# A change to a kernel

A Trainium2 kernel in Tile. Each change is traced through the code before it is run; then its result is given, and at the end why.

## The inputs

From the reference program:

~~~python
D_MODEL = 1024
BATCH = 1
SEQ = 1024
DEPTH = 2
DEC_BATCH = 8
DEC_SEQ = 8
PAST_LEN = 512
PAGE_SIZE = 128
N_META = 16
N_A_LAYERS = DEPTH // 2
N_B_LAYERS = DEPTH - N_A_LAYERS
H_A = 8
DK_A = D_MODEL // (2 * H_A)
DV_A = D_MODEL // H_A
CHUNK_A = 64
GATE_CAP = 15.0
H_B = 16
DH_B = D_MODEL // H_B
Q_BLOCK = 128
D_FF = -(-8 * D_MODEL // (3 * 256)) * 256
EPS = 1e-6
kernel_name = 'fox_mlstm_yoco_step'
_drawn_inputs = setup_inputs
def setup_inputs(seed: int = 0) -> dict:
    key = jax.random.key(seed)
    ks = jax.random.split(key, 32)
    f32 = jnp.float32
    n_pages = PAST_LEN // PAGE_SIZE
    n_phys = (DEC_BATCH * n_pages * 5) // 4
    HK, HV, HD = H_A * DK_A, H_A * DV_A, H_B * DH_B
    def nrm(k, shape, scale=1.0):
        return jax.random.normal(k, shape, f32) * scale
    def gain(k, shape):
        return 1.0 + 0.05 * jax.random.normal(k, shape, f32)
    page_table = jax.random.permutation(ks[8], n_phys)[:DEC_BATCH * n_pages].reshape(DEC_BATCH, n_pages).astype(jnp.int32)
    return {
        'x_prompt': nrm(ks[0], (BATCH, SEQ, D_MODEL)),
        'x_sample': nrm(ks[1], (DEC_BATCH, DEC_SEQ, D_MODEL)),
        'state_C': nrm(ks[2], (N_A_LAYERS, DEC_BATCH, H_A, DK_A, DV_A), 0.5),
        'state_n': nrm(ks[3], (N_A_LAYERS, DEC_BATCH, H_A, DK_A), 0.5),
        'state_m': nrm(ks[4], (N_A_LAYERS, DEC_BATCH, H_A)),
        'cache_k': nrm(ks[5], (n_phys, PAGE_SIZE, H_B, DH_B)),
        'cache_v': nrm(ks[6], (n_phys, PAGE_SIZE, H_B, DH_B)),
        'cache_logf': jax.nn.log_sigmoid(3.0 + nrm(ks[7], (n_phys, PAGE_SIZE, H_B))),
        'page_table': page_table,
        'meta_tokens': nrm(ks[9], (N_META, D_MODEL)),
        'norm_a': gain(ks[10], (N_A_LAYERS, D_MODEL)),
        'w_in_a': nrm(ks[11], (N_A_LAYERS, D_MODEL, 2 * HK + 2 * HV + 2 * H_A), D_MODEL ** -0.5),
        'b_ig_a': nrm(ks[12], (N_A_LAYERS, H_A), 0.5),
        'b_fg_a': 3.0 + nrm(ks[13], (N_A_LAYERS, H_A), 0.5),
        'mh_norm_a': gain(ks[14], (N_A_LAYERS, H_A, DV_A)),
        'w_out_a': nrm(ks[15], (N_A_LAYERS, HV, D_MODEL), HV ** -0.5),
        'norm_kv': gain(ks[16], (D_MODEL,)),
        'w_kvf': nrm(ks[17], (D_MODEL, 2 * HD + H_B), D_MODEL ** -0.5),
        'b_fg_b': 3.0 + nrm(ks[18], (H_B,), 0.5),
        'k_norm_b': gain(ks[19], (DH_B,)),
        'norm_b': gain(ks[20], (N_B_LAYERS, D_MODEL)),
        'w_qo_b': nrm(ks[21], (N_B_LAYERS, D_MODEL, HD + D_MODEL), D_MODEL ** -0.5),
        'q_norm_b': gain(ks[22], (N_B_LAYERS, DH_B)),
        'w_out_b': nrm(ks[23], (N_B_LAYERS, HD, D_MODEL), HD ** -0.5),
        'norm_ffn': gain(ks[24], (DEPTH, D_MODEL)),
        'w_gate_up': nrm(ks[25], (DEPTH, D_MODEL, 2 * D_FF), D_MODEL ** -0.5),
        'w_down': nrm(ks[26], (DEPTH, D_FF, D_MODEL), D_FF ** -0.5),
        'norm_final': gain(ks[27], (D_MODEL,)),
    }
def setup_inputs(seed=0):
    import zlib
    import numpy as np
    out = dict(_drawn_inputs(seed))
    spreads = {}
    factors = {'cache_logf': 2.945, 'norm_b': 8.0, 'q_norm_b': 8.0}
    for name, (base, spread) in spreads.items():
        noise = np.random.default_rng([zlib.crc32(name.encode()), seed]).standard_normal(out[name].shape)
        drawn = base * np.exp(spread * noise) if base else spread * noise
        out[name] = __import__('jax').numpy.asarray(drawn.astype(out[name].dtype))
    for name, factor in factors.items():
        out[name] = (out[name] * factor).astype(out[name].dtype)
    return out
~~~

## The kernel

This version passes the check below. Parts that the changes do not touch are left out, as marked.

~~~python
from contextlib import ExitStack
import concourse.bass as bass
import concourse.tile as tile
from concourse import mybir
from concourse.masks import make_identity
F32 = mybir.dt.float32
F32R = mybir.dt.float32r
I32 = mybir.dt.int32
AF = mybir.ActivationFunctionType
ALU = mybir.AluOpType
AX = mybir.AxisListType
PSUM = bass.MemoryType.PSUM
DRAM = bass.MemoryType.DRAM
P = 128
D = 1024
KT = D // P
NB, NQ = 8, 8
NS = NB * NQ
NM = 16
SEQ = 1024
# ... lines 21 to 23 left out
TT = [(0, T0)] + [(T0 + P * i, T0 + P * (i + 1)) for i in range(SEQ // P)]
NT = len(TT)
GRP = [(0, 1, 2), (3, 4, 5), (6, 7, 8)]
TS = [(TT[g[0]][0], TT[g[-1]][1]) for g in GRP]
SL = max(b - a for a, b in TS)
HA, DK, DV = 8, 64, 128
HB, DH = 16, 64
DFF = 2816
NF = DFF // P
# ... lines 33 to 42 left out
        cut = lambda t, a=0: t[:, a : a + KT * P].rearrange("p (k n) -> p k n", k=KT)
        flat = [h.rearrange("p k n -> p (k n)") for h in H]
        self.raw = [(cut(slots[0]), cut(slots[1])), (cut(flat[0]), cut(flat[0], KT * P)),
                    (cut(flat[2], 4 * SL), cut(flat[1], 2 * KT * P))]
        self.both = [(cut(slots[2 + i]), cut(slots[6 + i])) for i in range(4)]
    def load(self, x):
        c0 = x % 2 * DFF + x // 2 * 2 * P
        for i, r in enumerate(self.raw[x % 3]):
            self.net.nc.sync.dma_start(r, self.w[:, c0 + i * P : c0 + i * P + P].rearrange("(k p) n -> p k n", p=P))
    def split(self, x, i, to=None):
        self.net.split(self.raw[x % 3][i], *(to or self.both[i]))
    def sums(self, x, to=None):
        r = self.raw[x % 3]
        (a11, a12), (a21, a22) = ((y[:, :4], y[:, 4:]) for y in r)
        (s2, s4), (s3, s1) = ((y[:, :4], y[:, 4:]) for y in to or r)
        tt = self.net.nc.gpsimd.tensor_tensor
        tt(out=s1, in0=a21, in1=a22, op=ALU.add)
        tt(out=s3, in0=a11, in1=a21, op=ALU.subtract)
        tt(out=s2, in0=s1, in1=a11, op=ALU.subtract)
        tt(out=s4, in0=a12, in1=s2, op=ALU.subtract)
    def split_sums(self, x, i, at=None):
        self.net.split((at or self.raw[x % 3])[i], *self.both[2 + i])
# ... lines 65 to 68 left out
        self.net, self.y1, self.y2, self.g, self.sp, self.pp, self.T = net, H[1], H[2], g, sp, pp, Tx
# ... lines 70 to 74 left out
    def root(self):
        net, nc = self.net, self.net.nc
        ps = self.pp.tile([P, 512], F32, name=net.uid("nps"), tag="n")
        nc.tensor.matmul(ps[:, :SL], net.ones, net.sums[2], start=True, stop=True)
        self.r = self.sp.tile([P, SL], F32, name=net.uid("nr"), tag="nr")
        nc.scalar.activation(self.r, ps[:, :SL], AF.Sqrt, scale=1.0 / D, bias=net.eps)
# ... lines 81 to 95 left out
        self.t2 = [net.ny(net.uid("t2")) for z in range(2)]
# ... lines 97 to 115 left out
class Net:
    def __init__(self, ctx, tc, I, O):
        self.ctx, self.tc, self.nc, self.I, self.O = ctx, tc, tc.nc, I, O
        self.n = 0
    def pool(self, name, bufs=1, **kw):
        if kw.get("space") is not DRAM:
            kw.setdefault("reuse_waits", "tile")
        return self.tc.tile_pool(name=name, bufs=bufs, **kw)
    def uid(self, s):
        self.n += 1
        return f"{s}_{self.n}"
    def mm3(self, ps, sh, sl, mh, ml, first, last):
        mm = self.nc.tensor.matmul
        mm(ps, sh, mh, start=first, stop=False)
        mm(ps, sh, ml, start=False, stop=False)
        mm(ps, sl, mh, start=False, stop=last)
# ... lines 132 to 134 left out
        self.dram = self.ctx.enter_context(self.tc.tile_pool(name="scr", bufs=1, space=DRAM))
        self.c = c
        self.ident = c.tile([P, P], F32, name="ident")
        make_identity(nc, self.ident)
        self.ones = c.tile([P, P], F32, name="ones")
        nc.vector.memset(self.ones, 1.0)
        self.eps = c.tile([P, 1], F32, name="eps")
# ... lines 142 to 191 left out
    def split(self, src, hi, lo):
        self.nc.scalar.copy(hi, src)
        self.nc.vector.tensor_tensor(out=lo, in0=src, in1=hi.bitcast(F32), op=ALU.subtract)
# ... lines 195 to 212 left out
        self.X[t] = tuple(
            self.xp.tile([P, KT, n], F32R, name=self.uid(f"x{t}{s}"), tag=f"x{t}{s}") for s in "hl"
        )
# ... lines 216 to 226 left out
    def tm_proj(self, pieces, g, pp, tag, bufs, evac, then=None):
# ... lines 228 to 232 left out
        for i, (t0, t1) in enumerate(TT):
            m = t1 - t0
            ps = pp.tile([P, 512], F32, name=self.uid("tmps"), tag=tag, bufs=bufs)
# ... lines 236 to 242 left out
    def add_sq(self, H, t, m, sp, x):
        nc = self.nc
        t0, t1 = TS[t]
        n = t1 - t0
        if x == 0:
            self.sums[t] = sp.tile([P, SL], F32, name=self.uid("ns"), tag="ns", bufs=2)
            nc.scalar.activation(self.sums[t][:, :n], H[t][:, m], AF.Square)
            return
        sq = sp.tile([P, SL], F32, name=self.uid("nq"), tag="nq", bufs=2)[:, :n]
        nc.scalar.activation(sq, H[t][:, m], AF.Square)
        s = self.sums[t][:, :n]
        (nc.vector if x == KT - 1 else nc.gpsimd).tensor_tensor(out=s, in0=s, in1=sq, op=ALU.add)
    def norm_x(self, H, t, g, sp, pp, inplace=False, psum=False):
        nc = self.nc
        t0, t1 = TS[t]
        n = t1 - t0
        ps = pp.tile([P, 512], F32, name=self.uid("nps"), tag="n")
# ... lines 260 to 286 left out
    def run(self):
        nc, tc, I, O, ctx = self.nc, self.tc, self.I, self.O, self.ctx
        self.consts()
        self.hD = self.dram.tile([P, KT, T], F32, name="hD")
        self.X = {}
        self.wmin = 0
        self.slots = None
        cy, cb = ExitStack(), ExitStack()
        with ExitStack() as c1:
            self.xp = c1.enter_context(self.pool("x"))
            with ExitStack() as c2:
# ... lines 298 to 300 left out
                H = [v[:, : KT * (t1 - t0)].rearrange("p (k n) -> p k n", k=KT) for v, (t0, t1) in zip(vt, TS)]
# ... lines 302 to 307 left out
            H = [hp.tile([P, KT, t1 - t0], F32, name=f"Ht{t}") for t, (t0, t1) in enumerate(TS)]
            self.mlp(H, I["w_out_b"][0], 1)
    def mlp(self, H, w, l, heads=None, cb=None):
        nc = self.nc
        self.sums = {}
        with self.pool(self.uid("nsp")) as sp, self.pool(self.uid("npp"), bufs=2, space=PSUM) as pn:
            self.ny = lambda nm: sp.tile([P, 2, SL], F32, name=nm, tag="ny", bufs=3)
# ... lines 315 to 320 left out
            slots = {x: wp.tile([P, max(self.wmin, KT * P)], F32 if x < 2 else F32R, name=self.uid("slot"))
                     for x in (range(10) if cb else (*range(2, 10), 0, 1))}
            with ExitStack() as c:
# ... lines 324 to 327 left out
                load = lambda e, t: e.dma_start(H[t], self.hD[:, :, TS[t][0] : TS[t][1]])
                ws = []
                for m in range(KT):
                    cut = lambda a: a[:, : KT * P].rearrange("p (k n) -> p k n", k=KT)
                    if cb:
                        raw = wp.tile([P, KT, P], F32, name=self.uid("woraw"), tag="raw", bufs=1) if m < 4 else cut(slots[m % 2])
                    else:
                        raw = cut(slots[1 - m % 2])
# ... lines 336 to 356 left out
                if heads:
                    gate = heads(gp, c.enter_context(self.pool("ghp", bufs=2, space=PSUM)), "gh",
                                 lambda n: sp.tile([P, 2, SL], F32, name=n, tag="ny", bufs=3)[:, 0])
# ... lines 360 to 363 left out
                    while gate(1):
                        pass
                    load(nc.gpsimd, 1)
                    H2 = [2]
                    for t, m in ((0, 3), (1, 0), (1, 1), (0, 4), (1, 2), (0, 5), (1, 3), (0, 6), (1, 4), (0, 7), (1, 5),
                                 (1, 6), (1, 7)):
                        unit(t, m, m)
                        if not gate(2) and H2:
                            load(nc.gpsimd, H2.pop())
                    run = (x for t in range(2) for x in norm(t))
                else:
                    for m in range(KT):
                        unit(0, m, m)
                    run = norm(0)
                    for m in range(KT):
                        unit(1, m, m)
                        next(run, None)
                    for _ in run:
                        pass
                    run = norm(1)
                weights = PairWeights(self, self.I["w_gate_up"][l], slots, H)
                for x, m in enumerate((4, 5, 6, 7, 0, 1, 2, 3) if cb else range(KT)):
# ... lines 386 to 408 stand in the diff
                        nc.gpsimd.dma_start(self.hD[:, :, TS[t][0] : TS[t][1]], H[t])
                        return self.norm_x(H, t, None, sp, pn, psum=t < 2)
                    self.ffn(H, l, weights, norm2, each, after, self.first_values, self.first_weights)
                else:
                    fin = self.final_setup(sp)
                    self.ffn(H, l, weights, norm2, each, None, lambda fp, pp, last: self.final(H, last, fin, sp, (pp, pn)))
def _add(cls):
    def deco(f):
        setattr(cls, f.__name__, f)
        return f
    return deco
@_add(Net)
def load_x(self):
    nc, I = self.nc, self.I
    with self.pool("lx", bufs=2) as lp, self.pool("lxp", bufs=2, space=PSUM) as pp:
        gr = lp.tile([P, D], F32, name="gr", bufs=1)
        nc.scalar.dma_start(gr, I["norm_a"][0].partition_broadcast(P))
        for i, (t0, t1) in enumerate(TT):
# ... lines 427 to 459 left out
def phase_a(self, vt):
    nc, I, O = self.nc, self.I, self.O
# ... lines 462 to 466 left out
    with ExitStack() as c3:
# ... lines 468 to 472 left out
        self.fin = (tm, den, ssq)
# ... lines 474 to 491 left out
        pp = c3.enter_context(self.pool("ppA", bufs=2, space=PSUM))
        self.wpools(c3, 2, 3, side="left")
        self.cache_prep()
        def qk_out():
            for m in range(8):
                wh, wl = self.load_w([w_in[:, m * P : (m + 1) * P]])
# ... lines 498 to 531 left out
        def heads(gp, pp, tag="gh", op=None):
# ... lines 533 to 568 left out
        ps = pp.tile([P, 512], F32, name="csps")
        for n in range(NPG):
            nc.tensor.transpose(ps[:, n * P : n * P + P], lp[:, n].rearrange("p b h -> p (b h)"), self.ident)
        nc.scalar.activation(lt, ps, AF.Copy, scale=-1.0)
# ... lines 573 to 579 left out
    nc, I, O = self.nc, self.I, self.O
    tm, den, ssq = self.fin
    if True:
        bias = kp.tile([P, 16], F32, name="gbias")
# ... lines 584 to 692 left out
    nc, I, O = self.nc, self.I, self.O
# ... lines 694 to 696 left out
        for _ in range(n):
            next(fill, None)
    C = [kp.tile([P, 4, DV + 1], F32, name=f"C{a}") for a in range(3)]
    E = mybir.EngineType
# ... lines 701 to 705 left out
        load = lambda i: self.chunk_load(i, sets[i % 3], *args)
# ... lines 707 to 759 left out
    nc, O = self.nc, self.O
    for a in range(2):
        nc.gpsimd.dma_start(O["p_C"][0, 0, a::2].rearrange("j k v -> k j v"), C[a * 64 : a * 64 + 64, :, :DV])
    ps = pp.tile([P, P], F32, name="nnp", tag="cps")
# ... lines 764 to 770 left out
def chunk_load(self, i, rp, pp, kp, C, v, qkD, eD, wD, tm, eb=None):
    nc = self.nc
    t0, t1 = TT[i]
    L = t1 - t0
# ... lines 775 to 802 left out
    ps = pp.tile([P, 512], F32, name="n0p", tag="sps")
# ... lines 804 to 808 left out
    L = TT[i][1] - TT[i][0]
# ... lines 810 to 817 left out
    L = TT[i][1] - TT[i][0]
# ... lines 819 to 851 left out
        js = slice(2 * z, 2 * z + 2)
        ps = pp.tile([P, 2, DV + 1], F32, name=f"cp{i}{z}", tag="cps")
# ... lines 854 to 865 left out
def chunk_out(self, i, R, rp, pp, kp, C, v, qkD, eD, wD, tm, den, ssq, f, sp=None, exp=None):
    nc = self.nc
    L = TT[i][1] - TT[i][0]
# ... lines 869 to 924 left out
def squares(self, i, rp, v, ssq, junk=None):
    L = TT[i][1] - TT[i][0]
# ... lines 927 to 930 left out
def first_states(self, R, sp, pp, v, wcS, bm, f):
    nc, O = self.nc, self.O
# ... lines 933 to 945 left out
    L = T0
# ... lines 947 to 955 left out
    ps = pp.tile([P, P], F32, name="nnp", tag="cps")
# ... lines 957 to 963 left out
def norm_heads(self, t, v, rp):
# ... lines 965 to 974 left out
    nc.scalar.activation(f, f, AF.Sqrt, scale=1.0 / DV, bias=self.eps)
# ... lines 976 to 978 left out
    for x, i in enumerate(GRP[t]):
        L = TT[i][1] - TT[i][0]
        nc.vector.tensor_tensor(
            out=v(i)[:L, :, :DV], in0=v(i)[:L, :, :DV], in1=f[:L, x, :].unsqueeze(2).broadcast_to([L, HA, DV]),
            op=ALU.mult)
        yield
@_add(Net)
def gate_head(self, t, h, v, og, gp, pp, tag):
    nc = self.nc
    yh, yl = self.X[t] if h else self.new_x(t)
    g0, g1 = TS[t]
    n = g1 - g0
    ps = pp.tile([P, 512], F32, name=self.uid("ghps"), tag=tag)
    for i in GRP[t]:
        t0, t1 = TT[i]
        nc.tensor.transpose(ps[:, t0 - g0 : t1 - g0], v(i)[: t1 - t0, h, :DV], self.ident[: t1 - t0, : t1 - t0])
    y = gp.tile([P, SL], F32, name=self.uid("yg"), tag="yg", bufs=3)
    nc.vector.scalar_tensor_tensor(out=y[:, :n], in0=ps[:, :n], scalar=self.gain[:, G_MH + h : G_MH + h + 1],
                                   in1=og[:, :n], op0=ALU.mult, op1=ALU.mult)
    self.split(y[:, :n], yh[:, h, :], yl[:, h, :])
@_add(Net)
def ffn(self, H, l, weights, norm, each, after, end, early=None):
    nc, I = self.nc, self.I
    E = mybir.EngineType
    fixed = lambda *e: self.tc.manual_schedule(engines={E.PE, *e})
# ... lines 1004 to 1010 stand in the diff
        fs = [fs0[:, x * SL : x * SL + SL] for x in range(3)]
        fs += [flat[0][:, 2048 : 2048 + SL]] + [flat[2][:, a : a + SL] for a in (0, SL, 2 * SL, 3 * SL, 2560)]
        fs += [flat[1][:, a * SL : a * SL + SL] for a in range(5)]
        turn = [0]
# ... lines 1015 to 1021 stand in the diff
        keep = {}
        class Unit:
            def __init__(u, x, a=None):
                u.odd, u.f = x % 2, x // 2 * 2
# ... lines 1026 to 1034 stand in the diff
                                         stop=k == 3 and i == 2, skip_group_check=True)
            def done(u, t, i, o, src):
# ... lines 1037 to 1051 stand in the diff
                    self.mm3(ps, u.a[i][0][:, k], u.a[i][1][:, k], xh[:, k], xl[:, k], k == 0, k == KT - 1)
            def w_out(u, i):
                u.done(0, i, u.own(0, i), u.ps["w", i])
            def m1(u):
                u.product(1, half(u.a[0], 0), half(self.X[1], 0), True)
            def m1_out(u, o=None):
                u.c = place() if o is None else o
                nc.scalar.copy(u.c, u.ps[1])
            def m2(u):
                u.product(1, half(u.a[0], 1), half(self.X[1], 1), False)
            def m2_out(u):
                u.done(1, 0, u.own(1, 0), u.ps[1])
            def m6(u):
                u.product(2, half(u.s[0], 0), Tx[2], True)
            def m6_out(u):
                add(u.c, u.c, u.ps[2])
            def m7(u):
                u.product(3, half(u.s[1], 0), half(self.X[2], 0), True)
            def m7_out(u):
                u.v = place()
                add(u.v, u.c, u.ps[3])
            def m5(u):
                u.product(4, half(u.s[1], 1), Tx[1], True)
            def m5_out(u):
                add(u.v, u.v, u.ps[4])
                u.done(2, 1, u.v, u.v)
            def m4(u):
                u.product(3, half(u.a[1], 1), Tx[4], False)
            def m4_out(u):
                o = place()
                add(o, u.c, u.ps[3])
                u.done(1, 1, o, o)
            def m3(u):
                u.product(4, half(u.s[0], 1), half(self.X[2], 1), False)
# ... lines 1086 to 1129 stand in the diff
            weights.split(1, 0, a1)
            g, u = Unit(0), Unit(1, [a1, weights.parts(1)[0][1]])
            g.w(0, range(5))
            n.root()
            g.w(0, range(5, KT))
            g.w_out(0)
            g.do("m1")
            n.inverse()
            g.do("w1")
            n.scaled()
            g.do("m2")
            n.first()
            u.m1()
# ... lines 1143 to 1145 left out
            u.m2()
            n.third()
            g.m7()
            g.m6()
# ... lines 1150 to 1152 left out
            g.do("m5")
            n.fifth()
            weights.load(2)
            g.do("m4")
            weights.split(1, 1)
            weights.split_sums(1, 1, weights.raw[0])
            g.do("m3")
            u.w_out(0)
            u.m2_out()
            weights.split_sums(1, 0, weights.raw[0])
            u.do("w1", "m6")
            weights.split(2, 0)
            u.do("m7", "m5", "m4")
            weights.split(2, 1)
# ... lines 1167 to 1195 stand in the diff
            w_split(0)
            h_load(3)
            h_load(4)
            u.do("m7", "m5", "m4")
            w_split(1)
            u.do("m3")
            for i in range(2, 5):
                w_load(i)
            steps, acc, pend, hj = iter(()), {}, [], 2
            self.slot = (len(seq) - 4) % 4
# ... lines 1206 to 1230 stand in the diff
                    early(i - len(seq) + 3)
                if i + 2 in hseq:
                    h_split(hj)
# ... lines 1234 to 1247 stand in the diff
                for _ in end(fp, pp, 2):
                    pass
@_add(Net)
def final_setup(self, sp):
    g = sp.tile([P, D], F32, name="gfin")
    self.nc.scalar.dma_start(g, self.I["norm_final"].partition_broadcast(P))
    return g
@_add(Net)
def final(self, H, t, gr, sp, pools):
# ... lines 1257 to 1297 stand in the diff
    nc = self.nc
    self.value_scratch()
    halves = self.vhalves
    for t in range(3):
# ... lines 1302 to 1308 stand in the diff
                self.mm3(ps[:m, :256], xh, xl, wh[:, k % 4, :], wl[:, k % 4, :], k == 0, k == KT - 1)
            nc.scalar.copy(vs[:m, x], ps[:m, :256])
            for _ in range((4, 2, 2)[i] if i < 3 else 99):
                next(norm, None)
        self.value_rows(vs, 3 * t, slice(0, 256))
@_add(Net)
def first_weights(self, z):
    if z == 0:
        self.vhalves = []
    self.vhalves.append(self.load_w([self.I["w_kvf"][z * 512 : (z + 1) * 512, D : D + 256]], G_KV + 4 * z, nk=4))
@_add(Net)
def value_scratch(self):
    scr = lambda n, s: self.dram.tile(s, F32, name=n)
    self.vD = scr("vD", [NP, D])
    self.vsD = scr("vsD", [NS, D])
@_add(Net)
def value_rows(self, t, i0, cs):
    O = self.O
    n = t.shape[1]
# ... lines 1328 to 1336 left out
def phase_b(self, ys, w7, cb):
    nc, I, O = self.nc, self.I, self.O
# ... lines 1339 to 1347 left out
    with self.pool("fb", bufs=2) as fp, self.pool("fbp", bufs=2, space=PSUM) as pp:
# ... lines 1349 to 1378 left out
        for w, g, gi, dst, dstS in ((wkv, G_KV, 0, self.kD, self.kS), (wqo, G_B, 1, self.qD, self.qS)):
            gcol = gc[:, gi : gi + 1]
            for c in range(4):
                raw = fp.tile([P, NT, 256], F32, name=self.uid("raw"), tag="raw")
                nc.gpsimd.memset(raw[NS:, 0, :], 0.0)
                ss = fp.tile([P, NT, 4], F32, name=self.uid("ss"), tag="ss")
                nc.gpsimd.memset(ss, 1.0)
                def evac(i, m, ps):
                    nc.scalar.copy(raw[:m, i, :], ps[:m, :256])
                    sq = fp.tile([P, 256], F32, name=self.uid("sqb"), tag="sqb")
# ... lines 1389 to 1391 left out
                def turn(q, v4, c=c, raw=raw, gi=gi, gcol=gcol, dst=dst, dstS=dstS):
                    for hp in range(2):
                        f = 2 * c + hp
                        ps = pp.tile([P, 512], F32, name=self.uid("btp"), tag="bt")
                        g0, g1 = TS[q]
                        n = g1 - g0
                        for i in GRP[q]:
                            t0, t1 = TT[i]
                            nc.tensor.transpose(ps[:, t0 - g0 : t1 - g0], raw[: t1 - t0, i, hp * P : hp * P + P],
                                                self.ident[: t1 - t0, : t1 - t0])
                        hi = fp.tile([P, SL], F32R, name=self.uid("bhi"), tag="bhi")
                        lo = fp.tile([P, SL], F32R, name=self.uid("blo"), tag="blo")
                        nc.scalar.activation(hi[:, :n], ps[:, :n], AF.Copy, scale=gcol)
                        nc.vector.scalar_tensor_tensor(out=lo[:, :n], in0=ps[:, :n], scalar=gcol,
                                                       in1=hi[:, :n].bitcast(F32), op0=ALU.mult, op1=ALU.subtract)
                        o = max(NS - g0, 0)
                        for z, x in enumerate((hi, lo)):
                            nc.gpsimd.dma_start(dst[z][f, :, g0 + o - NS : g1 - NS], x[:, o:n].bitcast(F32))
                        if q == 0:
                            st = fp.tile([P, T0], F32, name=self.uid("bst"), tag="bst")
                            nc.vector.tensor_scalar(out=st, in0=ps[:, :T0], scalar1=gcol, scalar2=None, op0=ALU.mult)
                            nc.gpsimd.dma_start(dstS[f], st)
                    if gi == 0:
                        nc.gpsimd.tensor_tensor(out=v4, in0=v4, in1=gn.unsqueeze(1).broadcast_to([P, 12, DH]),
                                                op=ALU.mult)
                    if gi == 0 and q == 2:
                        out_rows(raw, flat(O["p_k"][0]), flat(O["s_k"].rearrange("b t h d -> (b t) h d")),
                                 slice(256 * c, 256 * c + 256))
# ... lines 1420 to 1431 left out
        w0 = gate(0)
        n = TS[0][1]
        ps = pp.tile([P, 512], F32, name="og0ps", tag="b", bufs=4)
# ... lines 1435 to 1464 left out
    self.slots = None
@_add(Net)
def forget(self, lf):
    nc, I, O = self.nc, self.I, self.O
# ... lines 1469 to 1490 left out
        ps = pp.tile([P, 8, HB], F32, name="fgcq", tag="fg")
# ... lines 1492 to 1495 left out
def softmax_rows(self, pool, s, n, mx, cq, tag, bufs=3, divide=True):
    nc = self.nc
    L = s.shape[0]
# ... lines 1499 to 1508 left out
    nc, I, O = self.nc, self.I, self.O
# ... lines 1510 to 1575 left out
    nc, I, O = self.nc, self.I, self.O
# ... lines 1577 to 1586 left out
        for _ in range(n):
            next(fill, None)
    def load(b):
        if b:
            self.load_page(sk, b)
        nck = s2.tile([P, PAST], F32, name=f"nck{b}", tag="nck")
        (nc.sync if b else nc.scalar).dma_start(nck, self.csE[b])
        vp = []
        for n in range(NPG):
            p = s2.tile([P, D], F32, name=f"vp{b}{n}", tag="vp", bufs=6)
            nc.sync.dma_start(p, I["cache_v"][bass.DynSlice(self.pages[b * NPG + n], 1)].rearrange(
                "a p h d -> (a p) (h d)"))
            vp.append(p)
        Q = qb[b % 2]
        for z in range(2):
            r = slice(z * 64, z * 64 + 64)
            for u in range(2):
                c = (2 * u + z) * NQ
                nc.vector.tensor_copy(Q[r, u::2, c : c + NQ], qt[r, u::2, b * NQ : (b + 1) * NQ])
        rows[b] = dict(kp=self.page.pop(b), vp=vp, nck=nck, Q=Q)
    def turn(b, n):
        R = rows[b]
        kT = R["kT", n] = early.pop(0) if early else s2.tile([P, 8, PAGE], F32, name=f"kT{b}{n}", tag="kT")
        for g in range(2):
            pk = pp.tile([P, 4, P], F32, name=f"ktp{b}{n}{g}", tag="kt")
            for j in range(4):
                nc.tensor.transpose(pk[:, j, :], R["kp"][n][:, (4 * g + j) * P : (4 * g + j + 1) * P], self.ident)
            (nc.scalar.copy if g else nc.vector.tensor_copy)(kT[:, 4 * g : 4 * g + 4, :], pk)
# ... lines 1615 to 1617 left out
            R["ps"] = pp.tile([P, PAST], F32, name=f"sps{b}", tag="s", bufs=1)
        for u in range(2):
            for c in range(4):
                nc.tensor.matmul(R["ps"][32 * c : 32 * c + 32, n * PAGE : (n + 1) * PAGE], R["Q"][:, 2 * c + u, :],
                                 R["kT", n][:, 2 * c + u, :], start=(u == 0), stop=(u == 1))
# ... lines 1623 to 1625 left out
        pn = R["pn"] = pp.tile([P, 512], F32, name=f"spn{b}", tag="sn", bufs=1)
# ... lines 1627 to 1631 left out
        nc.vector.tensor_tensor_reduce(out=s[:, :PAST], in0=R["ps"], in1=R["nck"], scale=1.0, scalar=NEG, op0=ALU.add,
                                       op1=ALU.max, accum_out=mx[:, 0:1])
# ... lines 1634 to 1638 left out
        s, pn = R["s"], R["pn"]
        pt = R["pt"] = s2.tile([P, 5, P], F32, name=f"ptS{b}", tag="ptS", bufs=1)
        ps = pp.tile([P, 4, P], F32, name=f"ptp{b}", tag="kt")
# ... lines 1642 to 1646 left out
    def product(b):
        R = rows[b]
        pt = R["pt"]
        po = R["po"] = pp.tile([P, 512], F32, name=f"po{b}", tag="po", bufs=1)
        for n in range(NPG + 1):
            for c in range(4):
                src, m = (R["vp"][n], P) if n < NPG else (vn, NS)
                nc.tensor.matmul(po[32 * c : 32 * c + 32, :256], pt[:m, n, 32 * c : 32 * c + 32],
                                 src[:, 256 * c : 256 * c + 256], start=(n == 0), stop=(n == NPG))
        od = s2.tile([P, 4, DH], F32, name=f"od{b}", tag="od", bufs=1)
        nc.vector.scalar_tensor_tensor(out=od, in0=po[:, :256].rearrange("p (x d) -> p x d", x=4), scalar=R["r"],
                                       in1=dm, op0=ALU.mult, op1=ALU.mult)
        o1 = R["o1"] = s2.tile([P, DH], F32, name=f"o1{b}", tag="o1", bufs=1)
        nc.vector.tensor_reduce(out=o1, in_=od.rearrange("p x d -> p d x"), op=ALU.add, axis=AX.X)
# ... lines 1661 to 1714 left out
        nm = sp.tile([P, NM], F32, name=f"nm{g}")
# ... lines 1716 to 1727 left out
        pn = pp.tile([P, 512], F32, name=f"mps{g}", tag="sn", bufs=1)
# ... lines 1729 to 1747 left out
    for _ in fill:
# ... lines 1749 to 1751 left out
QG = (0, 3, 1, 2)
# ... lines 1753 to 1785 left out
        def place_k(hp, nm=None):
# ... lines 1787 to 1813 left out
        first, firstc, firsts = {}, {}, {}
# ... lines 1815 to 1817 left out
        first[1], firstc[1] = place_k(1), place_c(1)
# ... lines 1819 to 1826 left out
        first[0] = [place_k(0, "qh")]
# ... lines 1828 to 1862 left out
                    ps = [pp.tile([P, 512], F32, name=f"sp{hp}_{qb}_{c}_{z}", tag="sp", bufs=3) for z in range(2)]
# ... lines 1864 to 1970 left out
        groups = [(hp, g) for hp in range(8) for g in QG]
# ... lines 1972 to 1978 left out
        E = mybir.EngineType
# ... lines 1980 to 2038 left out
def kernel(**inputs):
# ... lines 2040 to 2044 left out
    arrays, I, O = {}, {}, {}
    for name in _INS:
        a = _np.ascontiguousarray(inputs[name])
        arrays[f"in_{name}"] = a
        I[name] = nc.dram_tensor(f"in_{name}", a.shape, _mybir.dt.from_np(a.dtype), kind="ExternalInput").ap()
# ... lines 2050 to 2055 left out
~~~

## The check

Each version is built for the chip and then run in the instruction-level simulator with its race detector on. The run must end, and the outputs must be finite and agree with the reference within bounds. A version can fail by a data race, a semaphore race, a deadlock, NaN or inf, wrong values, a read of memory that it has not written, or a refusal by the build. The simulator fills memory that was never written with NaN and refuses most reads of bytes that still belong to an earlier tile. Tile gives a tile its slot at its first write; tiles of one tag take their slots in the order in which the code first writes them, while other ready work may be reordered; a deadlock over slots is found when the kernel is built.

## Change 1, to the kernel above

~~~diff
--- before.py
+++ after.py
@@ -386,23 +386,24 @@
                     unit(2, m, x)
                     for _ in range(2):
                         next(run, None)
-                    if x == 3:
+                    if x == 0:
                         weights.load(0)
-                    elif x == 4:
-                        weights.load(1)
-                    elif x == 5:
+                    elif x == 1:
                         weights.split(0, 0)
+                    elif x == 2:
                         weights.split(0, 1)
                         weights.sums(0)
-                    elif x == 6:
+                    elif x == 3:
+                        weights.load(1)
+                    elif x == 4:
                         weights.split_sums(0, 0)
                         weights.split_sums(0, 1)
+                        weights.sums(1, weights.raw[0])
                 for _ in run:
                     pass
-                weights.sums(1, weights.raw[0])
                 self.slots = slots
             with cw if not cb else ExitStack():
-                each = lambda t, m: self.add_sq(H, t, m, sp, m)
+                each = lambda t, m, x: self.add_sq(H, t, m, sp, x)
                 norm2 = lambda Tx: TwoNorms(self, H, G_F + 8 * l, sp, pn, Tx)
                 if cb:
                     def after(t):
@@ -1004,7 +1005,11 @@
     wd = I["w_down"][l]
     size = [b - a for a, b in TS]
     flat = [h.rearrange("p k n -> p (k n)") for h in H]
-    hT = [self.dram.tile([P, NF, n], F32, name=f"hT{l}_{t}") for t, n in enumerate(size)]
+    NC = NF // 2
+    hT = self.dram.tile([P, NF, size[0]], F32, name=f"hT{l}")
+    hB = {x: self.dram.tile([P, NC, SL], F32, name=f"hB{l}_{x}") for x in ("B11", "B21", "B22", "T1", "T2", "T3", "T4")}
+    sD = self.dram.tile([2, 2, NC, P, 512], F32, name=f"sD{l}")
+    quarters = lambda w: w.rearrange("(j k p) (i n) -> p j k i n", k=2, p=P, i=2)
     with self.pool(f"ffn{l}") as fp, self.pool(f"ffnp{l}", space=PSUM) as pp:
         Tx = {x: tuple(fp.tile([P, 4, SL], F32R, name=f"T{l}_{x}{s}") for s in "hl") for x in (2, 1, 4)}
         fs0 = fp.tile([P, 3 * SL], F32, name=f"fs{l}")
@@ -1015,7 +1020,7 @@
         def place():
             turn[0] += 1
             return fs[(turn[0] - 1) % len(fs)]
-        bank = lambda nm, tag: pp.tile([P, 512], F32, name=self.uid(nm), tag=tag, bufs=2 if tag == "f" else 4)
+        bank = lambda nm: pp.tile([P, 512], F32, name=self.uid(nm), tag="d", bufs=6)
         tt = nc.vector.tensor_tensor
         add = lambda o, i, j: tt(out=o, in0=i, in1=j, op=ALU.add)
         half = lambda w, z: tuple(y[:, 4 * z : 4 * z + 4] for y in w)
@@ -1026,9 +1031,9 @@
                 b, u.s = weights.parts(x)
                 u.a = a or b
                 u.ps, u.c = {}, None
-            def product(u, b, w, x, first, tag="d"):
+            def product(u, b, w, x, first):
                 if first:
-                    u.ps[b] = bank(f"m{b}", "d")[:, :SL]
+                    u.ps[b] = bank(f"m{b}")[:, :SL]
                 for k in range(4):
                     for i, (p, q) in enumerate(((0, 0), (0, 1), (1, 0))):
                         nc.tensor.matmul(u.ps[b], w[p][:, k], x[q][:, k], start=first and k == i == 0,
@@ -1037,15 +1042,27 @@
                 n = size[t]
                 if u.odd:
                     tt(out=o[:, :n], in0=src[:, :n], in1=keep[t, i][:, :n], op=ALU.mult)
-                    nc.sync.dma_start(hT[t][:, u.f + i], o[:, :n])
+                    keep[t, i] = o
+                    if t == 0:
+                        nc.sync.dma_start(hT[:, u.f + i], o[:, :n])
+                    elif (t, i) != (2, 0):
+                        u.store(f"B{i + 1}{t}", o)
                 else:
                     nc.scalar.activation(o[:, :n], src[:, :n], AF.Silu)
                     keep[t, i] = o
+            def store(u, x, o):
+                nc.sync.dma_start(hB[x][:, u.f // 2], o)
+            def turns(u):
+                b11, b12, b21, b22 = (keep[x] for x in ((1, 0), (2, 0), (1, 1), (2, 1)))
+                t1, t2, t4 = place(), place(), place()
+                for x, o, a, b in (("T1", t1, b12, b11), ("T2", t2, b22, t1), ("T3", b12, b22, b12), ("T4", t4, b21, t2)):
+                    tt(out=o, in0=a, in1=b, op=ALU.subtract)
+                    u.store(x, o)
             def own(u, t, i):
                 return keep[t, i] if u.odd else place()
             def w(u, i, ks=range(KT)):
                 if 0 in ks:
-                    u.ps["w", i] = bank("fps", "f")
+                    u.ps["w", i] = bank("fps")
                 ps = u.ps["w", i][:, : size[0]]
                 xh, xl = self.X[0]
                 for k in ks:
@@ -1086,44 +1103,74 @@
             def m3_out(u):
                 add(u.c, u.c, u.ps[4])
                 u.done(2, 0, u.c, u.c)
+                if u.odd:
+                    u.turns()
             def do(u, *names):
                 for n in names:
                     i = [int(n[1])] if n[0] == "w" else []
                     n = "w" if i else n
                     getattr(u, n)(*i)
                     getattr(u, n + "_out")(*i)
+        wq, sq = quarters(wd), sD.rearrange("k i j p n -> p j k i n")
+        thirds = [(j, c, min(192, 512 - c)) for j in range(NC) for c in (0, 192, 384)]
+        part = {}
+        def third_load(x):
+            if 0 <= x < len(thirds):
+                j, c, n = thirds[x]
+                y = self.ny(f"ws{l}_{x}").rearrange("p k n -> p (k n)")[:, : 4 * n].rearrange("p (k i n) -> p k i n", k=2, i=2)
+                part[x] = y
+                for k in range(2):
+                    nc.gpsimd.dma_start(y[:, k], wq[:, j, k, :, c : c + n])
+        def third_sums(x):
+            if 0 <= x < len(thirds):
+                j, c, n = thirds[x]
+                y = part.pop(x)
+                a11, a21, a12, a22 = (y[:, k, i] for k in range(2) for i in range(2))
+                add(a22, a21, a22)
+                for o, a, b in ((a21, a11, a21), (a11, a22, a11), (a12, a12, a11)):
+                    tt(out=o, in0=a, in1=b, op=ALU.subtract)
+                for k in range(2):
+                    nc.gpsimd.dma_start(sq[:, j, k, :, c : c + n], y[:, k])
         cut = lambda ts, n: [tuple(y.rearrange("p k n -> p (k n)")[:, i * 2 * SL : i * 2 * SL + 2 * SL] for y in ts)
                              for i in range(n)]
-        NC = NF // 2
-        seq = [(t, z, c) for t in range(3) for z in range(2)
-               for c in ((*range(1, NC), 0) if (t, z) == (2, 1) else range(NC))]
-        hseq = [i for i, (t, z, c) in enumerate(seq) if z == 0 or (t, c) == (2, 0)]
+        groups = [(0,)] + [(j, j + 1) for j in range(1, NC, 2)]
+        A = lambda i, k: lambda js: wq[:, js[0] : js[-1] + 1, k, i]
+        S = lambda i, k: lambda js: sq[:, js[0] : js[-1] + 1, k, i]
+        rounds = [(A(0, 0), "B11"), (S(0, 0), "T2"), (A(0, 1), "B21"), (S(1, 0), "T3"), (A(1, 1), "T4"), (S(1, 1), "T1"),
+                  (S(0, 1), "B22")]
+        seq = [(0, z, c) for z in range(2) for c in range(NC)]
+        seq += [(1, r, g) for r in range(7) for g in groups]
+        hseq = [i for i, (t, z, c) in enumerate(seq) if t or z == 0]
         hraw, hpart, wraw, wpart = {}, {}, {}, {}
-        def h_load(j):
-            if j < len(hseq):
-                t, z, c = seq[hseq[j]]
-                n = size[t]
-                hraw[j] = self.ny(f"hr{l}_{j}").rearrange("p k n -> p (k n)")[:, : 2 * n].rearrange("p (k n) -> p k n", k=2)
-                nc.gpsimd.dma_start(hraw[j], hT[t][:, 2 * c : 2 * c + 2])
-        def h_split(j):
-            if j < len(hseq):
-                t, z, c = seq[hseq[j]]
-                x0, x1, x2 = (cut(self.X[y], n) for y, n in ((0, 3), (1, 4), (2, 4)))
-                a = [y for x in (2, 1, 4) for y in cut(Tx[x], 2)] + x2
-                y = a[2] if z else [x0 + x1 + a[:4], a[4:] + x1 + a[:1], a[1:] + a[:1] + a[1:2]][t][c]
-                hpart[t, c] = tuple(p[:, : 2 * size[t]].rearrange("p (k n) -> p k n", k=2) for p in y)
-                self.split(hraw.pop(j), *hpart[t, c])
-        view = lambda y: y[:, : KT * P].rearrange("p (k n) -> p k n", k=2)
+        def h_load(y):
+            if y < len(hseq):
+                t, z, c = seq[hseq[y]]
+                n, m = (SL, len(c)) if t else (size[0], 2)
+                hraw[y] = self.ny(f"hr{l}_{y}").rearrange("p k n -> p (k n)")[:, : m * n].rearrange("p (k n) -> p k n", k=m)
+                nc.gpsimd.dma_start(hraw[y], hB[rounds[z][1]][:, c[0] : c[-1] + 1] if t else hT[:, 2 * c : 2 * c + 2])
+        def h_split(y):
+            if y < len(hseq):
+                t, z, c = seq[hseq[y]]
+                if t:
+                    o = [y for x in (2, 1, 4) for y in cut(Tx[x], 2)][y % 6]
+                else:
+                    o = [y for t, n in ((0, 3), (1, 4), (2, 4)) for y in cut(self.X[t], n)][c]
+                r = hraw.pop(y)
+                m, n = r.shape[1:]
+                hpart[t, z if t else 0, c] = tuple(p[:, : m * n].rearrange("p (k n) -> p k n", k=m) for p in o)
+                self.split(r, *hpart[t, z if t else 0, c])
+        view = lambda y, m: y[:, : m * 512].rearrange("p (k n) -> p k n", k=m)
         def w_load(i):
             if i < len(seq):
                 t, z, c = seq[i]
-                wraw[i] = view((self.slots[0], self.slots[1], fs0)[i % 3])
-                nc.sync.dma_start(wraw[i], wd[2 * c * P : 2 * c * P + 2 * P, 512 * z : 512 * z + 512].rearrange(
-                    "(k p) n -> p k n", p=P))
+                m = len(c) if t else 2
+                wraw[i] = view((self.slots[0], self.slots[1], fs0)[i % 3], m)
+                nc.sync.dma_start(wraw[i], rounds[z][0](c) if t else wq[:, c, :, z])
         def w_split(i):
             if i < len(seq):
-                wpart[i] = tuple(view(self.slots[y + i % 4]) for y in (2, 6))
-                self.split(wraw.pop(i), *wpart[i])
+                r = wraw.pop(i)
+                wpart[i] = tuple(view(self.slots[y + i % 4], r.shape[1]) for y in (2, 6))
+                self.split(r, *wpart[i])
         with fixed(E.DVE, E.Activation):
             n = norm(Tx)
             a1 = tuple(y.rearrange("p k n -> p (k n)")[:, : KT * P].rearrange("p (k n) -> p k n", k=KT) for y in Tx[4])
@@ -1167,29 +1214,40 @@
             weights.sums(2)
             weights.load(3)
             u.do("m3")
-            weights.split_sums(2, 0)
-            weights.split_sums(2, 1)
-        with fixed():
+            for y in range(2):
+                third_load(y)
+            third = iter(range(len(thirds)))
+            def next_third():
+                y = next(third, len(thirds))
+                third_sums(y)
+                third_load(y + 2)
             for x in range(2, NF - 1):
                 if x + 2 < NF:
                     weights.load(x + 2)
                 u = Unit(x)
-                u.do("w0", "w1", "m1", "m6", "m2")
+                u.do("w0", "w1")
+                weights.split_sums(x, 0)
+                weights.split_sums(x, 1)
+                u.do("m1", "m6")
+                next_third()
+                u.do("m2")
                 weights.split(x + 1, 0)
-                u.do("m7", "m5", "m4")
+                u.do("m7", "m5")
+                next_third()
+                u.do("m4")
                 weights.split(x + 1, 1)
                 weights.sums(x + 1)
                 if x == NF - 2:
-                    for j in range(3):
-                        h_load(j)
+                    for y in range(3):
+                        h_load(y)
                 u.do("m3")
-                weights.split_sums(x + 1, 0)
-                weights.split_sums(x + 1, 1)
-        with fixed(E.DVE, E.Activation):
             u = Unit(NF - 1)
+            u.do("w0", "w1")
+            weights.split_sums(NF - 1, 0)
+            weights.split_sums(NF - 1, 1)
             w_load(0)
             w_load(1)
-            u.do("w0", "w1", "m1")
+            u.do("m1")
             h_split(0)
             h_split(1)
             u.do("m6", "m2")
@@ -1206,25 +1264,42 @@
             def ends(t):
                 nonlocal steps
                 steps = after(t) if after else end(fp, pp, t)
+            goes = [((1, 0),), ((1, 1), (2, 1), (2, 0)), ((1, 0),), ((2, 1),), ((1, 1),), ((2, 1),), ((2, 0),)]
+            whole = {2: (1, 0), 4: (1, 1), 5: (2, 1), 6: (2, 0)}
+            count = [0, 0, 0]
+            def square(t, m):
+                each(t, m, count[t])
+                count[t] += 1
             for i, (t, z, c) in enumerate(seq):
                 n = size[t]
-                lead, last = i % NC == 0, i % NC == NC - 1
+                if t:
+                    lead, last = c == groups[0], c == groups[-1]
+                    fresh, shut = lead and z not in (1, 4, 6), last
+                else:
+                    lead, last = c == 0, c == NC - 1
+                    fresh, shut = lead, last
                 wh, wl = wpart.pop(i)
-                ah, al = hpart[t, c]
+                ah, al = hpart[t, z if t else 0, c]
+                nk = wh.shape[1]
                 for m in range(4):
-                    if lead:
-                        acc[m] = bank("dps", "d")
+                    if fresh:
+                        acc[m] = bank("dps")
                     o = acc[m][:, :n]
                     ms = slice(m * P, m * P + P)
-                    for k in range(2):
-                        self.mm3(o, wh[:, k, ms], wl[:, k, ms], ah[:, k], al[:, k], lead and k == 0, last and k == 1)
+                    for k in range(nk):
+                        for x, (p, q) in enumerate(((wh, ah), (wh, al), (wl, ah))):
+                            nc.tensor.matmul(o, p[:, k, ms], q[:, k], start=fresh and k == x == 0,
+                                             stop=last and k == nk - 1 and x == 2, skip_group_check=True)
                     if last:
-                        add(H[t][:, 4 * z + m], H[t][:, 4 * z + m], o)
-                        pend.append(lambda t=t, m=4 * z + m: each(t, m))
+                        for s, y in goes[z] if t else ((0, z),):
+                            add(H[s][:, 4 * y + m], H[s][:, 4 * y + m], o)
+                        if not t or z in whole:
+                            s, y = whole[z] if t else (0, z)
+                            pend.append(lambda s=s, m=4 * y + m: square(s, m))
                         if i == len(seq) - 1:
                             while pend:
                                 pend.pop(0)()
-                if last and z and t < 2:
+                if last and (t, z) in ((0, 1), (1, 4)):
                     pend.append(lambda t=t: ends(t))
                 w_split(i + 2)
                 if len(seq) - 4 < i < len(seq) - 1 and after:
@@ -1234,14 +1309,17 @@
                     h_load(hj + 3)
                     hj += 1
                 w_load(i + 5)
-                if i in (2, 16, 38):
-                    y = (2, 16, 38).index(i)
+                if i in (2, 14, 30):
+                    y = (2, 14, 30).index(i)
                     nc.gpsimd.dma_start(H[y], self.hD[:, :, TS[y][0] : TS[y][1]])
-                next(steps, None)
+                for _ in range(2 if t and z > 4 else 1):
+                    next(steps, None)
                 if not last:
                     for _ in range(2):
                         if pend:
                             pend.pop(0)()
+            for _ in steps:
+                pass
             if after:
                 end(fp, pp, after(2))
             else:
@@ -1257,41 +1335,44 @@
     nc, O = self.nc, self.O
     pp, pn = pools
     s0 = TS[t][0]
-    ss = pn.tile([P, 512], F32, name=self.uid("fss"), tag="n")
     r = sp.tile([P, 3], F32, name=self.uid("fr"), tag="fr", bufs=2)
     nc.vector.memset(r, 1.0)
-    tiles = [(x, i, TT[i][0], TT[i][1]) for x, i in enumerate(GRP[t])]
-    turned = []
+    tiles = [(i, TT[i][0], TT[i][1]) for i in GRP[t]]
     out = H[(2, 0, 1)[t]].rearrange("p k n -> p (k n)")
     out = [out[:, x % 5 * 512 : x % 5 * 512 + 512] for x in range(6)]
-    for x, i, t0, t1 in tiles:
+    def turn(i, t0, t1):
+        ps = []
+        for g in range(2):
+            ps.append(pp.tile([P, 512], F32, name=self.uid("fin"), tag="d", bufs=6) if t == 2 else
+                      pn.tile([P, 512], F32, name=self.uid("fin"), tag="n"))
+            for k in range(4):
+                nc.tensor.transpose(ps[g][: t1 - t0, k * P : k * P + P], H[t][:, 4 * g + k, t0 - s0 : t1 - s0], self.ident)
+        return ps
+    def root():
+        ss = pn.tile([P, 512], F32, name=self.uid("fss"), tag="n")
+        for y, (_, a, b) in enumerate(tiles):
+            nc.tensor.matmul(ss[: b - a, y : y + 1], self.sums[t][:, a - s0 : b - s0], self.ones[:, 0:1],
+                             start=True, stop=True)
+            nc.scalar.activation(r[: b - a, y : y + 1], ss[: b - a, y : y + 1], AF.Sqrt, scale=1.0 / D,
+                                 bias=self.eps[: b - a])
+        nc.vector.reciprocal(r, r)
+    if t < 2:
+        root()
+        yield
+    for x, (i, t0, t1) in enumerate(tiles):
         L = t1 - t0
+        ps = turn(i, t0, t1)
+        if t == 2 and x == 0:
+            root()
         for g in range(2):
-            d = t == 2 and x
-            ps = pp.tile([P, 512], F32, name=self.uid("fin"), tag="d" if d else "f", bufs=4 if d else 2)
-            for k in range(4):
-                nc.tensor.transpose(ps[:L, k * P : k * P + P], H[t][:, 4 * g + k, t0 - s0 : t1 - s0], self.ident)
-            turned.append(ps)
-            if (x, g) == (0, 1):
-                for y, _, a, b in tiles:
-                    nc.tensor.matmul(ss[: b - a, y : y + 1], self.sums[t][:, a - s0 : b - s0], self.ones[:, 0:1],
-                                     start=True, stop=True)
-                    nc.scalar.activation(r[: b - a, y : y + 1], ss[: b - a, y : y + 1], AF.Sqrt, scale=1.0 / D,
-                                         bias=self.eps[: b - a])
-                nc.vector.reciprocal(r, r)
-            if x == 0 and g == 0:
-                continue
-            for xx, gg in (((0, 0), (0, 1)) if x == 0 else ((x, g),)):
-                _, ii, a, b = tiles[xx]
-                L = b - a
-                gs = slice(gg * 512, gg * 512 + 512)
-                o = out.pop(0)
-                nc.vector.scalar_tensor_tensor(out=o[:L], in0=turned[2 * xx + gg][:L], scalar=r[:L, xx : xx + 1],
-                                               in1=gr[:L, gs], op0=ALU.mult, op1=ALU.mult)
-                if ii == 0:
-                    nc.sync.dma_start(O["y_sample"].rearrange("b t d -> (b t) d")[:, gs], o[:NS])
-                else:
-                    nc.sync.dma_start(O["y_prompt"][0, (ii - 1) * P : ii * P, gs], o)
+            gs = slice(g * 512, g * 512 + 512)
+            o = out.pop(0)
+            nc.vector.scalar_tensor_tensor(out=o[:L], in0=ps[g][:L], scalar=r[:L, x : x + 1], in1=gr[:L, gs],
+                                           op0=ALU.mult, op1=ALU.mult)
+            if i == 0:
+                nc.sync.dma_start(O["y_sample"].rearrange("b t d -> (b t) d")[:, gs], o[:NS])
+            else:
+                nc.sync.dma_start(O["y_prompt"][0, (i - 1) * P : i * P, gs], o)
         yield
 @_add(Net)
 def first_values(self, fp, pp, norm):
@@ -1302,7 +1383,7 @@
         vs = self.ny(f"vf{t}").rearrange("p k t -> p (k t)").rearrange("p (i d) -> p i d", i=3)
         for x, i in enumerate(GRP[t]):
             m = TT[i][1] - TT[i][0]
-            ps = pp.tile([P, 512], F32, name=self.uid("tmps"), tag="f", bufs=2)
+            ps = pp.tile([P, 512], F32, name=self.uid("tmps"), tag="d", bufs=6)
             for k in range(KT):
                 wh, wl = halves[k // 4]
                 xh, xl = self.x_tile(i, k)
~~~

### Trace

1. Hunks in order.
 - `mlp`: `load`, `split`, `sums` and `split_sums` of pairs 0 and 1 move earlier in the `unit(2, m, x)` loop. `each` takes a count.
 - `ffn` DRAM: one `hT`, seven `hB` tensors, and `sD` for weight sums.
 - `bank`: tags "f"(2) and "d"(4) merge into "d"(6).
 - `done`/`turns`: B and T blocks are stored.
 - `third_load`/`third_sums`: weight sums go through `ny` tiles.
 - `seq`, `h_*`, `w_*`: 22 + 7·6 = 64 steps.
 - Middle loop: `split_sums` is delayed, and DVE/Activation order is now fixed.
 - Down loop: `goes`, `whole`, `count`, and reloads of H at 2, 14, 30.
 - `final` and `first_values`: tags "n" and "d".

2. Is the algebra right? `third_sums` unpacks (k,i) as a11, a21, a12, a22. It leaves S1=a21+a22 at (i1,k1), S3=a11−a21 at (i1,k0), S2=S1−a11 at (i0,k0) and S4=a12−S2 at (i0,k1). `turns` gives T1=B12−B11, T2=B22−T1, T3=B22−B12 and T4=B21−T2. The rounds are A11·B11, S2·T2, A12·B21, S3·T3, A22·T4, S1·T1, S4·B22, each matching its product. With `fresh` off at z=1, 4, 6, the sums into H are C11=P1+P2, C21=(P1+P6)+(P7+P4), C22=(P1+P6)+P7+P5 and C12=(P1+P6)+(P5+P3). All four are the Winograd forms, with the sign of T4 folded in.

3. Do the row blocks agree? `quarters` puts row 256j+128k+p at (j,k). `done` writes `B{i+1}{t}` at `u.f // 2`, so block u.f+i has k=i. `keep[(2, 0)]` is B12. It is never stored and no round reads it. T3 overwrites it after T1 has read it.

4. PSUM accumulation: round 1 continues in banks whose last matmul had `stop=True` and that DVE has read. The Trainium skill's PSUM page says that a `first_mm` matmul clears the bits, that `last_mm` has no observable effect on hardware and that a synchronised read of a partial sum is allowed, so P6 adds to P1. Each bank holds one group, so no other start clears it.

5. Bank count: "d" 6 plus "n" 2 makes 8. In the hand-ordered part, `u.m1` stays live until `u.m2_out`. Beside it come at most `u.w(0)`, `g.m7`, `g.m6` and `g.m5`: five in six slots, even under rotation. In the down loop four accumulators are live, and a fresh bank waits only for adds issued earlier. `final` for t<2 takes "n" for `root`, finishes with it at the Sqrt, then takes two "n" for `turn`. No later instruction is needed for an earlier slot.

6. `place()` ring: 3 + 1 + 5 + 5 = 14 places. A pair takes 6 (even), 3 (odd `m1_out`, `m7_out`, `m4_out`) and 3 (`turns`), which is 12. So no kept value is reissued before `turns` reads it. A reissue after 14 overwrites bytes with outstanding stores, an ordering that Tile tracks.

7. `ny` has bufs=3, 768 columns. `third_load` uses 4·192=768, or 512 for c=384. There are 33 thirds and 19·2=38 calls to `next_third`, so all are summed by x=18. `h_load(0..2)` comes at x=20 with the ring free. In the loop `h_split(hj)` frees a slot before `h_load(hj + 3)`. The two `t2` tiles of `TwoNorms` were allocated before `third_load(0)`. Their hidden last uses are lines of the norm, which ends at `n.fifth()`.

8. Raw weights: in iteration x, `load(x + 2)` fills raw[(x+2)%3], while sums(x) wait in raw[x%3] and x+1 is in the third. At x=2: raw 1, 2, 0, distinct. `split_sums(x, ...)` writes `both[2]`, `both[3]` after the previous unit's m3 and before m6 and m7 read them. For unit 21, raw[0] is slots 0 and 1. `w_load(0)` and `w_load(1)` now follow both `split_sums`, so the sums are consumed first.

9. Down slots: `w_split(0)` overwrites `both[0]` after m2, and `w_split(1)` overwrites `both[1]` after m4. In the loop `w_split(i + 2)` frees raw (i+2)%3, which `w_load(i + 5)` takes. A view needs 1024 columns; fs0 has 1152. `h_split` y=11 lands in piece 5 of six Tx pieces, with lookahead two, while t=0 pieces sit in X only: 3+4+4=11 for c=0..10. At i=20, 22 is in `hseq` as index 11 and hj is 11.

10. H reuse at the end (l=1): `ends(0)` is popped at i=24. Root runs at 25 and tiles at 26, 27, 28, writing into H[2]. The H[2] reload is at 30 and its first add at 33. H[1] is loaded at 14 and first added at 27. `ends(1)` is popped at i=54 after squares x=4..7 of t=1. Steps 55..63 run twice each, then `for _ in steps` drains. t=2 writes into H[1] after that drain.

11. Squares: `count[1]` gets 4 at z=2 and 4 at z=4; `count[2]` gets 4 at z=5 and 4 at z=6. x==0 therefore creates the sum first in every case. The "ns" slot of t=0 is free long before sums[2].

12. `self.slot` = 60 % 4 = 0. `early(0)` runs at i=61 after `w_split(63)`, and slot 0 held i=60, finished. Consistent.

13. Earlier loads in `mlp`: is H[0] still needed when `load(1)` writes flat[0][0:2048] at x=3? With `heads`, `norm(0)` runs in this loop, and eight `next` calls have gone by instead of ten. 2048 columns reach k=6 of 336-wide blocks; k=7 starts at 2352. One leading yield would still leave k=0..6 done. The body of `norm` is left out, so the exact count is not settled here. `split(0, 0)` at x=1 writes slots 2 and 6; `split_sums` at x=4 writes 4, 5, 8, 9. With m order 4..7 first, this fits weights held pairwise in those slots, but their placing is left out too.

14. Fixed order on DVE and Activation: each instruction waits only on work earlier in program order, so program order itself is a valid schedule. The DMAs of `ffn` are [P,n], [P,m,n] or [P,m,512], legal. No new operand puts GpSimd on PSUM.

15. Weighing: algebra, rings, slots and reloads all close on printed lines. The riskiest access is the earlier `weights.load(1)` over H[0] beside `norm(0)`, whose lines are unseen; the 2048-column extent gives it margin. The H[2] reload closes with `if i in (2, 14, 30)` against tiles ending at 28. The forecast is a pass, with residual risk in the hidden `mlp` lines.

Verdict before the run: it passes the check (chance of passing: 77 in 100).

### Result

The version passed the check. It also gave the right result on a Trainium2 chip.

## Why change 1 passed

A near version read memory that it had not written, or went out of bounds:

~~~text
RuntimeError: Attempt to read data for sbuf tensor x1l_624_11696 (id: 563) accessed memory that's potentially conflicting with
  - x1l_426_5630 (line 214, 
~~~

From that version to this one:

~~~diff
--- before.py
+++ after.py
@@ -1215,31 +1215,38 @@
             weights.load(3)
             u.do("m3")
-            weights.split_sums(2, 0)
-            weights.split_sums(2, 1)
-        with fixed():
+            for y in range(2):
+                third_load(y)
+            third = iter(range(len(thirds)))
+            def next_third():
+                y = next(third, len(thirds))
+                third_sums(y)
+                third_load(y + 2)
             for x in range(2, NF - 1):
                 if x + 2 < NF:
                     weights.load(x + 2)
                 u = Unit(x)
-                for y in range(2):
-                    third_load(2 * x - 4 + y)
-                u.do("w0", "w1", "m1", "m6", "m2")
+                u.do("w0", "w1")
+                weights.split_sums(x, 0)
+                weights.split_sums(x, 1)
+                u.do("m1", "m6")
+                next_third()
+                u.do("m2")
                 weights.split(x + 1, 0)
-                u.do("m7", "m5", "m4")
+                u.do("m7", "m5")
+                next_third()
+                u.do("m4")
                 weights.split(x + 1, 1)
                 weights.sums(x + 1)
-                for y in range(2):
-                    third_sums(2 * x - 4 + y)
                 if x == NF - 2:
                     for y in range(3):
                         h_load(y)
                 u.do("m3")
-                weights.split_sums(x + 1, 0)
-                weights.split_sums(x + 1, 1)
-        with fixed(E.DVE, E.Activation):
             u = Unit(NF - 1)
+            u.do("w0", "w1")
+            weights.split_sums(NF - 1, 0)
+            weights.split_sums(NF - 1, 1)
             w_load(0)
             w_load(1)
-            u.do("w0", "w1", "m1")
+            u.do("m1")
             h_split(0)
             h_split(1)
@@ -1303,12 +1310,15 @@
                     hj += 1
                 w_load(i + 5)
-                if i in (2, 14, 28):
-                    y = (2, 14, 28).index(i)
+                if i in (2, 14, 30):
+                    y = (2, 14, 30).index(i)
                     nc.gpsimd.dma_start(H[y], self.hD[:, :, TS[y][0] : TS[y][1]])
-                next(steps, None)
+                for _ in range(2 if t and z > 4 else 1):
+                    next(steps, None)
                 if not last:
                     for _ in range(2):
                         if pend:
                             pend.pop(0)()
+            for _ in steps:
+                pass
             if after:
                 end(fp, pp, after(2))
~~~

The easiest break is the handover of `norm_x` for t = 1 to `first_values` in the layer that has `after`. `ends(1)` is queued at i = 51 behind four squares and popped at i = 54, so `steps` can advance only in i = 55 to 63.

The near version called `next(steps, None)` once per step. That is nine advances, and nothing finished the generator before `end(fp, pp, after(2))`. `first_values` advances only the t = 2 norm while it reads `x_tile(i, k)` for every group. A part of the new X[1] not yet split would then be read while its bytes still belonged to the old tile. The message names that pair: a read of `x1l_624_11696` against `x1l_426_5630`.

Here rounds 5 and 6 advance twice, giving 18, and `for _ in steps: pass` guarantees completion whatever the generator's length. The yields of `norm_x` are left out, so its exact count is not shown. The deciding rule is the checker's: it refuses most reads, under a new tile, of bytes that still belong to an earlier tile, and it refused this one. It comes from the message; the order of the calls comes from the code.

The reload moved from 28 to 30 guards another spot: in this version `final` for t = 0 writes its last tile into H[2] at i = 28, after that step's reload line. That fault alone is not run.

The trace in hindsight. The forecast was right. Step 10 came nearest: it counted `ends(1)` at i = 54, the doubled steps 55 to 63 and the drain. It applied them only to the l = 1 `final` and H[1]. The reads of the new X[1] by `first_values`, which the drain protects, were never followed, so the main risk was closed only by half. Steps 7 and 13 rested partly on left-out lines: the last uses of the `t2` tiles, the yields of `norm(0)` and the placing of the output weights. The pass settles for the simulator the doubt over `weights.load(1)` above H[0], and the right result on the chip is a separate run that shows no harm there.

To carry over. When a reordered loop shortens the stretch in which an interleaved generator is advanced, count its advances from creation to the first read of what it writes, and look for a line that drains it before that read.
